# A change to a kernel

A Trainium2 kernel in raw Bass. Each change is traced through the code before it is run; then its result is given, and at the end why.

## The inputs

From the reference program:

~~~python
D_MODEL = 2048
BATCH = 1
SEQ = 256
DEPTH = 2
POOL_WIDTH = D_MODEL // 2
POOL_WINDOWS = (2, 4, 8, 16)
POOL_GROUP = POOL_WIDTH // len(POOL_WINDOWS)
HEAD_DIM = 128
N_HEADS = (D_MODEL - POOL_WIDTH) // HEAD_DIM
N_KV = 2
GROUP_SIZE = N_HEADS // N_KV
ATT_WIDTH = N_HEADS * HEAD_DIM
KV_WIDTH = N_KV * HEAD_DIM
CMP_LEN = 32
CMP_STRIDE = 16
SLC_LEN = 64
SLC_TOPK = 16
WIN = 512
Q_BLOCK = 128
SLC_Q_CHUNK = 32
D_FF = -(-8 * D_MODEL // (3 * 256)) * 256
IN_COLS = POOL_WIDTH + ATT_WIDTH + 6 * KV_WIDTH + 3 * N_HEADS
NORM_EPS = 1e-6
NEG_INF = -1e30
FORCE_BONUS = 1e3
kernel_name = "hymba_pool_nsa_alibi_adaln_block"
_drawn_inputs = setup_inputs
def setup_inputs(seed: int = 0) -> dict:
    key = jax.random.key(seed)
    ks = jax.random.split(key, 17)
    f32 = jnp.float32
    nrm = lambda k, shape, s: jax.random.normal(k, shape, f32) * s
    L = DEPTH
    return {
        "x": nrm(ks[0], (BATCH, SEQ, D_MODEL), 1.0),
        "c": nrm(ks[1], (BATCH, D_MODEL), 1.0),
        "w_ada": nrm(ks[2], (L, D_MODEL, 6 * D_MODEL), 0.5 * D_MODEL ** -0.5),
        "b_ada": nrm(ks[3], (L, 6 * D_MODEL), 0.02),
        "norm_g": 1.0 + nrm(ks[4], (L, 2, D_MODEL), 0.05),
        "w_in": nrm(ks[5], (L, D_MODEL, IN_COLS), D_MODEL ** -0.5),
        "q_gain": 1.0 + nrm(ks[6], (L, HEAD_DIM), 0.05),
        "k_gain": 1.0 + nrm(ks[7], (L, 3, HEAD_DIM), 0.05),
        "pe_cmp": nrm(ks[8], (L, 2, CMP_LEN, HEAD_DIM), 0.5),
        "w_cmp1": nrm(ks[9], (L, 2, CMP_LEN * HEAD_DIM, HEAD_DIM), (CMP_LEN * HEAD_DIM) ** -0.5),
        "w_cmp2": nrm(ks[10], (L, 2, HEAD_DIM, HEAD_DIM), HEAD_DIM ** -0.5),
        "w_pool": nrm(ks[11], (L, len(POOL_WINDOWS), POOL_GROUP, POOL_GROUP), POOL_GROUP ** -0.5),
        "pool_scale": 1.0 + nrm(ks[12], (L, POOL_WIDTH), 0.05),
        "w_out": nrm(ks[13], (L, D_MODEL, D_MODEL), D_MODEL ** -0.5),
        "w_gate_up": nrm(ks[14], (L, D_MODEL, 2 * D_FF), D_MODEL ** -0.5),
        "w_down": nrm(ks[15], (L, D_FF, D_MODEL), D_FF ** -0.5),
    }
def setup_inputs(seed=0):
    import zlib
    import numpy as np
    out = dict(_drawn_inputs(seed))
    spreads = {}
    factors = {'q_gain': 8.0, 'k_gain': 8.0, 'pool_scale': 4.175}
    for name, (base, spread) in spreads.items():
        noise = np.random.default_rng([zlib.crc32(name.encode()), seed]).standard_normal(out[name].shape)
        drawn = base * np.exp(spread * noise) if base else spread * noise
        out[name] = __import__('jax').numpy.asarray(drawn.astype(out[name].dtype))
    for name, factor in factors.items():
        out[name] = (out[name] * factor).astype(out[name].dtype)
    return out
~~~

## The kernel

This version passes the check below. Parts that the changes do not touch are left out, as marked.

~~~python
from collections import namedtuple
from contextlib import ExitStack
import numpy as np
import concourse.bass as bass
from concourse import mybir
ALU = mybir.AluOpType
ACT = mybir.ActivationFunctionType
F32 = mybir.dt.float32
F32R = mybir.dt.float32r
I32 = mybir.dt.int32
X = mybir.AxisListType.X
P = 128
D, T, DEPTH = 2048, 256, 2
TOKS = T // P
KT = D // P
POOL, HEADS, KV, DH = 1024, 8, 2, 128
# ... lines 17 to 19 left out
CMP_LEN, CMP_STRIDE = 32, 16
# ... lines 21 to 41 left out
TILES = T_MLP + PARTS * PART_TILES + LAST_TILES
# ... lines 43 to 77 left out
S_USE = ordered(
# ... lines 79 to 82 left out
M_USE = ordered(
# ... lines 84 to 86 left out
A_USE = ordered(
# ... lines 88 to 93 left out
B_USE = ordered(
# ... lines 95 to 156 left out
    last, out = {}, []
# ... lines 158 to 170 left out
        n, before = last.get(s, (0, None))
        out.append((s, n, before))
        last[s] = (n + 1, q)
# ... lines 174 to 189 left out
CV = {"pool_scale": 0, "q_gain": 8, "k_gain": 9, "pe": 12}
# ... lines 191 to 196 left out
K_OWN = K_FOLD + BLK
# ... lines 198 to 217 left out
def pool_matrices():
    out = np.zeros((P, len(POOL_WINDOWS), 3 * P), np.float32)
    t = np.arange(T)
    for i, w in enumerate(POOL_WINDOWS):
        count = np.minimum(t + 1, w)
        m = np.where((t[:, None] <= t[None, :]) & (t[:, None] > t[None, :] - w), 1.0 / count[None, :], 0.0)
        m = m - np.eye(T)
        out[:, i, :T] = m[:P]
        out[:, i, T:] = m[P:, P:]
# ... lines 227 to 237 left out
    def __init__(self, sem, per_layer, per_part=0, start=0):
        self.sem, self.per_layer, self.per_part, self.start = sem, per_layer, per_part, start
    def at(self, here, n):
        return here.value(n + self.start, self.per_layer, self.per_part)
class Bank:
    def __init__(self, tile, full, free):
        self.tile, self.full, self.free = tile, full, free
def build(nc, x_in, x_turned, stream, w_ada, vec, vec_all, c_row, const, gate_row, out):
    ctx = ExitStack()
    with ctx:
        def sb(name, shape, dt=F32):
            return ctx.enter_context(nc.sbuf_tensor(name, shape, dt))
        def count(name, per_layer=0, per_part=0, start=0):
            return Count(ctx.enter_context(nc.semaphore(name)), per_layer, per_part, start)
# ... lines 252 to 255 left out
        h_hi, h_lo = sb("h_hi", [P, KT, T], F32R), sb("h_lo", [P, KT, T], F32R)
        a_hi, a_lo = sb("a_hi", [P, PART_KT, T], F32R), sb("a_lo", [P, PART_KT, T], F32R)
# ... lines 258 to 261 left out
        mod = sb("mod", [P, 4, KT])
        half_sum, gate_col = sb("half_sum", [P, GROUP]), sb("gate_col", [P, KT])
        k_sb = sb("k_sb", [P, K_N])
        bufa = sb("bufa", [P, 2, 512])
        bufb = sb("bufb", [P, 2, 512])
        uc = sb("uc", [P, 1024])
        kT = sb("kT", [P, 2, KV, T])
# ... lines 269 to 271 left out
        pooledT = sb("pooledT", [P, 2, T])
# ... lines 273 to 295 left out
        ps = [ctx.enter_context(nc.psum_tensor(f"ps{b}", [P, 512], F32)) for b in range(8)]
# ... lines 297 to 299 left out
        bank_a = Bank(ps[5], count("a_full", a_uses, 3), count("a_free", a_uses, 3, 1))
        bank_b = Bank(ps[6], count("b_full", b_uses, 3), count("b_free", b_uses, 3, 1))
# ... lines 302 to 306 left out
        x_added, turned_landed = [count(f"x_added{n}") for n in range(4)], count("turned_landed")
        root_ready = count("root_ready", 1)
        squares_summed, first_staged, first_h = count("squares_summed"), count("first_staged"), count("first_h")
        cv_landed, nv_landed = count("cv_landed", 16), count("nv_landed")
        hi_ready = count("hi_ready", HALVES, PART_HALVES)
        lo_ready = count("lo_ready", HALVES, PART_HALVES)
        gemm_done = count("gemm_done", 2 * HALVES, 2 * PART_HALVES, 8)
        chunk_free = [count(f"chunk_free{b}", CHUNKS // 2, PART_CHUNKS // 2, 1) for b in range(4)]
# ... lines 315 to 321 stand in the diff
        squared = count("squared", 16, 0, 8)
        silu_done = count("silu_done", 12 * PARTS + 2 * LAST_UP, 12)
        ff_hi = count("ff_hi", 6 * PARTS + LAST_UP, 6)
        cond_ready = count("cond_ready")
        c_landed, ones_ready, c_spread = count("c_landed"), count("ones_ready"), count("c_spread")
        ada_summed = count("ada_summed")
        scale_ready = count("scale_ready")
# ... lines 329 to 334 left out
        dve_step = count("dve_step")
# ... lines 336 to 343 left out
        product = (bufa[:, 0], pooledT[:].rearrange("p k t -> p (k t)"))
# ... lines 345 to 356 left out
        def _(sp):
# ... lines 358 to 361 left out
            def load(n):
                s, cols = n % 4, tile_cols(n % TILES)
# ... lines 364 to 371 left out
                sp.dma_start(raw[s][:, 0:cols], flat[n, :, 0:cols]).then_inc(raw_landed[s].sem, 16)
# ... lines 373 to 402 left out
        def _(pool):
# ... lines 404 to 415 left out
            for layer in range(DEPTH):
                here.layer = layer
                for t in range(TILES):
                    if layer == 0 and t == T_U0:
                        pool.wait_ge(gemm_done.sem, gemm_done.start + 2 * UNSPLIT)
                        pool.wait_ge(h_ready.sem, 8)
# ... lines 422 to 425 left out
                    if layer == 0 and t == 45:
                        pool.wait_ge(bank_b.full.sem, bank_b.full.at(here, B_USE["heads 3"] + 1))
# ... lines 428 to 430 left out
                    if layer == 0 and t in X_AT:
                        n = X_AT.index(t)
                        cols = slice(n * 512, (n + 1) * 512)
                        pool.wait_ge(x_updated.sem, x_updated.at(here, 2 * n + 2))
                        pool.dma_start(x[:, :, cols], x_in.rearrange("(q p) d -> p q d", p=P)[:, :, cols],
                                       accum_op=ALU.add).then_inc(x_added[n].sem, 16)
# ... lines 437 to 440 left out
        def _(pe):
# ... lines 442 to 448 left out
            def window_chunk():
                return [(bank.tile, bank.free.sem, bank.free.at(here, uses["kv"]))
                        for bank, uses in ((bank_s, S_USE), (bank_m, M_USE))]
# ... lines 452 to 472 left out
            def tile(t, banks, rows, first, last, between=None, normed=None):
                passes = ((0, whi), (1, whi), (0, wlo)) if normed is None else ((0, whi), (0, wlo), (1, whi))
                for a in range(2):
                    if normed is not None:
                        pe.wait_ge(norm_hi.sem, norm_hi.at(here, normed + a + 1))
# ... lines 478 to 482 left out
                    for i, (low, w) in enumerate(passes):
                        if w is wlo:
                            pe.wait_ge(lo_ready.sem, lo_ready.at(here, half_of(t) + a + 1))
                        if low and normed is not None:
                            pe.wait_ge(h_ready.sem, h_ready.at(here, normed + a + 1))
# ... lines 488 to 510 left out
            def first_pair(which, t, chunks):
                meet, split = meeting(here.layer, which)[0], 8 * (which - 1)
                for tok in range(TOKS):
                    for i in range(2):
                        for a in range(2):
                            if tok == 0:
                                split_ready(t + i, a)
                            if i == 0:
# ... lines 519 to 521 left out
                                if tok == 0:
                                    pe.wait_ge(early_hi.sem, 2 * meet + a + 1)
                                else:
                                    pe.wait_ge(norm_hi.sem, norm_hi.at(here, split + a + 1))
                                s, cols = (half_of(t) + a) % 4, slice(tok * P, (tok + 1) * P)
# ... lines 527 to 533 left out
                                if tok == 0:
                                    pe.wait_ge(early_h.sem, 2 * meet + a + 1)
                                else:
                                    pe.wait_ge(h_ready.sem, h_ready.at(here, split + a + 1))
# ... lines 538 to 574 left out
            def norm_turn(which, j):
                bank, uses = (bank_a, A_USE) if j % 2 == 0 else (bank_b, B_USE)
                pe.wait_ge(bank.free.sem, bank.free.at(here, uses[f"norm{which} {j}"]))
# ... lines 578 to 590 left out
            def early_turn(layer, which, j):
                bank, uses = (bank_a, A_USE) if j == 0 else (bank_b, B_USE)
                meet, there = meeting(layer, which)[0], layer_of(layer)
                pe.wait_ge(bank.free.sem, bank.free.at(there, uses[f"norm{which} {j}"]))
                pe.wait_ge(early_staged.sem, 2 * meet + j + 1)
                turn_block(bank, j, 0).then_inc(early_turned.sem, 1)
# ... lines 597 to 600 left out
            def norm(which, t0, chunks):
# ... lines 602 to 623 left out
            def first_chunks(chunks):
# ... lines 625 to 643 left out
                pe.wait_ge(h_ready.sem, 8)
            def stage_turn(bank, use, st, tok, n, stage=None):
                stage = bufb[:, tok] if stage is None else stage
                pe.wait_ge(bank.free.sem, bank.free.at(here, use))
# ... lines 648 to 714 left out
            def kcmp_turn():
                pe.wait_ge(bank_a.free.sem, bank_a.free.at(here, A_USE["kcmp"]))
# ... lines 717 to 720 left out
            def cmp_scores(g):
                pe.wait_ge(bank_m.free.sem, bank_m.free.at(here, M_USE[f"cmp scores {g}"]))
                pe.wait_ge(bank_a.free.sem, bank_a.free.at(here, A_USE["kcmp"] + 1))
                pe.wait_ge(bank_a.free.sem, bank_a.free.at(here, A_USE[f"q {g}"] + 1))
                if g == 0:
                    pe.wait_ge(bank_b.free.sem, bank_b.free.at(here, B_USE["q 0"] + 1))
# ... lines 727 to 734 left out
            def scores(n):
                u, g, q, h, nk = step_of(n)
                pe.wait_ge(bank_s.free.sem, bank_s.free.at(here, S_USE[f"scores {n}"]))
                if n == 0:
                    pe.wait_ge(bank_a.free.sem, bank_a.free.at(here, A_USE["q 0"] + 1))
                    pe.wait_ge(bank_b.free.sem, bank_b.free.at(here, B_USE["q 0"] + 1))
                pe.matmul(bank_s.tile[:, 0:2 * nk], qT[:, q, h, :], kT[:, :, g, 0:nk], start=True,
                          stop=True).then_inc(bank_s.full.sem, 1)
            def probs_turn(n):
                u, g, q, h, nk = step_of(n)
                pe.wait_ge(bank_a.free.sem, bank_a.free.at(here, A_USE[f"probs {n}"]))
# ... lines 746 to 756 left out
            def head_out(n):
                u, g, q, h, nk = step_of(n)
                r = n % REP
                if r == 0:
                    pe.wait_ge(bank_b.free.sem, bank_b.free.at(here, B_USE[f"heads {u}"]))
                pe.wait_ge(bank_a.free.sem, bank_a.free.at(here, A_USE[f"probs {n}"] + 1))
# ... lines 763 to 769 left out
                if r == REP - 1:
                    pe.wait_ge(bank_s.free.sem, bank_s.free.at(here, S_USE[f"cmp probs {u}"] + 1))
                    pe.matmul(bank_b.tile[:], vcmp[:, g, :], pcT[:], start=False, stop=True)\
                        .then_inc(bank_b.full.sem, 1)
# ... lines 774 to 801 left out
            def mix(i):
                pe.wait_ge(bank_a.free.sem, bank_a.free.at(here, A_USE[f"mix {i}"]))
# ... lines 804 to 839 left out
            def mlp_part(o, ups, groups, last=False):
                t0, c0 = T_MLP + o * PART_TILES, C_MLP + o * PART_CHUNKS
                def use(k):
# ... lines 843 to 845 left out
                def turn(k):
                    pe.wait_ge(bank_of(k).free.sem, bank_of(k).free.at(here, use(k)))
# ... lines 848 to 850 left out
                    for i in range(2):
                        for tok in range(TOKS):
                            at = (i * TOKS + tok) * P
                            src = tok * 256 + i * P
# ... lines 855 to 864 left out
                for m in range(4 * ups, 4 * ups + (3 if last else 4) * groups):
                    n, g = divmod(m - 4 * ups, groups)
                    if n == 0:
                        for k in (2 * g, 2 * g + 1):
                            pe.wait_ge(bank_of(k).free.sem, bank_of(k).free.at(here, use(k) + 1))
# ... lines 870 to 873 left out
            pe.sem_inc(gemm_done.sem, 8)
            for b in range(4):
                pe.sem_inc(chunk_free[b].sem, 1)
            for bank in (bank_s, bank_m, bank_a, bank_b):
                pe.sem_inc(bank.free.sem, 1)
            pe.sem_inc(bank_b.full.sem, 4)
            pe.sem_inc(bank_b.free.sem, 4)
            for s in range(4):
                pe.sem_inc(raw_free[s].sem, T_Q0[0] // 4)
            pe.wait_ge(ones_ready.sem, 1)
            pe.wait_ge(c_landed.sem, 32)
            for i in range(4):
                pe.matmul(ps[i][:], pooledT[0:1, 0, 0:P], (bufa, bufb)[i // 2][0:1, i % 2, :], start=True, stop=True)\
# ... lines 887 to 889 left out
            for layer in range(DEPTH):
# ... lines 891 to 895 left out
                else:
                    norm(1, T_KV, chunks)
                for i, t in enumerate((*T_Q0, *T_Q1)):
                    if t == 24:
                        hidden_fold()
                        stage_turn(bank_a, A_USE["q 0"], ST_Q0, 0, 4)
                        stage_turn(bank_b, B_USE["q 0"], ST_Q0 + 1, 1, 4)
# ... lines 903 to 925 left out
                for n, tiles in enumerate(T_PASS1):
                    for i, t in enumerate(tiles):
                        attention_side(t)
                        if n == 0 and i == 0:
                            for j in (0, 1):
                                pe.wait_ge(bank_a.free.sem, bank_a.free.at(here, A_USE[f"mix {j}"] + 1))
                        if n == 0 and i == 1:
                            for u in (0, 1):
                                pe.wait_ge(bank_b.free.sem, bank_b.free.at(here, B_USE[f"heads {u}"] + 1))
                        tile(t, chunk(C_PASS1 + n), a_rows(2 * i), i == 0, i == 1, lambda t=t: middle(t))
                for n in range(3):
                    for i in range(2):
                        t = T_PASS2 + 2 * n + i
                        attention_side(t)
                        if n == 0 and i == 0:
                            for j in (2, 3):
                                pe.wait_ge(bank_a.free.sem, bank_a.free.at(here, A_USE[f"mix {j}"] + 1))
                        if n == 0 and i == 1:
                            for u in (2, 3):
                                pe.wait_ge(bank_b.free.sem, bank_b.free.at(here, B_USE[f"heads {u}"] + 1))
# ... lines 946 to 955 left out
        def _(act):
# ... lines 957 to 986 left out
            def copy_window():
                for tok, bank in enumerate((bank_s, bank_m)):
# ... lines 989 to 991 left out
                    act.sem_inc(bank.full.sem, 1)
# ... lines 993 to 995 left out
            def take(bank, use, dst, src, scale=1.0):
                act.wait_ge(bank.full.sem, bank.full.at(here, use + 1))
                act.activation(dst, src, ACT.Copy, scale=scale).then_inc(bank.free.sem, 1)
            def norm(which, t0):
                meet, old = meeting(here.layer, which)
                squares = 6 if which == 2 else 14
                updated = 14 if which == 2 else 16 + 8 * PARTS + 6
                bank_uses = ((bank_a, A_USE), (bank_b, B_USE))
# ... lines 1004 to 1007 left out
                def stage_block(j, tok):
                    return act.activation(bufb[:, j % 2, tok * 256:(tok + 1) * 256],
                                          x[:, tok, j * 256:(j + 1) * 256], ACT.Copy, scale=rs[:, tok:tok + 1])
                def stage(j):
                    stage_block(j, 0)
                    stage_block(j, 1).then_inc(norm_staged.sem, 1)
                def modulate(j, i, src, cols):
                    k = 2 * j + i
                    return act.activation(bufa[:, j % 2, i * T + cols.start:i * T + cols.stop],
# ... lines 1017 to 1022 stand in the diff
                square(squares, 3, 0, updated + 1, old)
                split_hi(t0, 0)
                split_hi(t0, 1)
                act.wait_ge(rs_of_block.sem, 2 * meet + 1)
                for j in range(2):
                    stage_block(j, 0).then_inc(early_staged.sem, 1)
# ... lines 1029 to 1038 stand in the diff
                act.wait_ge(rs_of_block.sem, 2 * meet + 2)
                for j in range(2):
                    stage_block(j, 1).then_inc(norm_staged.sem, 1)
                for j in range(8):
                    bank, uses = bank_uses[j % 2]
                    use = uses[f"norm{which} {j}"]
                    cols = slice(P, T) if j < 2 else slice(0, T)
                    if j % 2 == 0:
                        act.wait_ge(scale_ready.sem, mod_groups(here.layer, which, j))
                    if which == 2 and j == 2:
                        split_hi(t0 + 2, 0)
# ... lines 1050 to 1059 stand in the diff
                        split_hi(t0 + 2, 1)
                    for t in after.get(j, ()):
                        split_hi(t0 + t, 0)
                        split_hi(t0 + t, 1)
            def first_norm():
                act.wait_ge(turned_landed.sem, 16)
                for i in range(8):
                    if i >= 2:
# ... lines 1068 to 1070 left out
                for p in range(8):
                    act.wait_ge(first_staged.sem, p // 2 + 1)
                    act.wait_ge(scale_ready.sem, p + 1)
                    for k in (2 * p, 2 * p + 1):
                        act.activation(xT[:, k, :], xT[:, k, :], ACT.Identity, bias=mod[:, 0, k:k + 1],
                                       scale=mod[:, 1, k:k + 1]).then_inc(first_h.sem, 1)
                    act.wait_ge(first_h.sem, 2 * p + 2)
                    act.activation(h_hi[:, 2 * p:2 * p + 2, :].rearrange("p k t -> p (k t)"),
                                   xT[:, 2 * p:2 * p + 2, :].rearrange("p k t -> p (k t)"), ACT.Copy)\
                        .then_inc(norm_hi.sem, 1)
                act.sem_inc(norm_staged.sem, 8)
                act.sem_inc(hi_ready.sem, UNSPLIT)
# ... lines 1083 to 1088 left out
            def square(i, n, tok, updated, place=here):
                act.wait_ge(x_updated.sem, x_updated.at(place, updated))
                act.wait_ge(squared.sem, squared.at(place, i - 1))
                act.activation(h_hi[:, 8 + 2 * tok:10 + 2 * tok, :].rearrange("p k t -> p (k t)"),
                               x[:, tok, n * 512:(n + 1) * 512], ACT.Square,
                               accum_out=ssq[:, tok, n:n + 1]).then_inc(squared.sem, 1)
            def exp(n):
                u, g, q, h, nk = step_of(n)
                act.wait_ge(bank_s.free.sem, bank_s.free.at(here, S_USE[f"scores {n}"] + 1))
                for b in range(2):
                    row = bufa[:, n % 2, b * nk:(b + 1) * nk]
                    last = act.activation(row, row, ACT.Exp, scale=-1.0, bias=nmax[:, n % 2, b:b + 1],
                                          accum_out=sums[:, n % 2, b:b + 1])
                last.then_inc(exped.sem, 1)
            def weigh(n):
                nk = step_of(n)[4]
                act.wait_ge(fac_ready.sem, fac_ready.at(here, n + 1))
                for b in range(2):
                    row = bufa[:, n % 2, b * nk:(b + 1) * nk]
                    last = act.activation(row, row, ACT.Copy, scale=fac[:, n % 2, b:b + 1])
# ... lines 1109 to 1113 left out
            def heads_to_rows(u):
                g, q = u // TOKS, u % TOKS
                act.wait_ge(bank_b.full.sem, bank_b.full.at(here, B_USE[f"heads {u}"] + 1))
                dst = a_hi[:, 8:12, q * P:(q + 1) * P] if g == 0 else h_hi[:, 0:4, q * P:(q + 1) * P]
                act.activation(dst, bank_b.tile[:].rearrange("p (r t) -> p r t", r=REP), ACT.Copy)\
                    .then_inc(heads_hi.sem, 1)
            def mixed(i):
                act.wait_ge(bank_a.full.sem, bank_a.full.at(here, A_USE[f"mix {i}"] + 1))
                if i % 2 == 1:
                    act.sem_inc(raw_free[T_POOL[i // 2] % 4].sem, 1)
                for d in range(2):
                    k = 2 * i + d
                    last = act.activation(a_hi[:, k, :], bank_a.tile[:, d * T:(d + 1) * T], ACT.Copy,
                                          scale=cv[:, CV["pool_scale"] + k:CV["pool_scale"] + k + 1])
                last.then_inc(mix_hi.sem, 1)
            def period(t, nxt):
# ... lines 1130 to 1132 left out
                if t == 11:
                    copy_selected()
                    for tok, (bank, uses) in enumerate(((bank_a, A_USE), (bank_b, B_USE))):
                        take(bank, uses["kv 0"],
# ... lines 1137 to 1140 left out
                if t == 15:
                    act.wait_ge(bank_s.full.sem, bank_s.full.at(here, S_USE["logits"] + 1))
                    act.sem_inc(raw_free[T_GL % 4].sem, 1)
                    act.wait_ge(blocks_ready.sem, blocks_ready.at(here, 2))
                    act.activation(uc[:, 2 * P:4 * P], bank_s.tile[:, 0:T], ACT.Copy).then_inc(bank_s.free.sem, 1)
                    act.wait_ge(cv_landed.sem, cv_landed.at(here, 16))
                    take_keys(0)
                if t == 17:
                    act.wait_ge(bank_s.full.sem, bank_s.full.at(here, S_USE["gates turned"] + 1))
                    act.activation(gates[:].rearrange("p q h b -> p q (h b)"),
                                   bank_s.tile[:, 0:TOKS * BLK].rearrange("p (q n) -> p q n", q=TOKS)[:, :, 0:24],
                                   ACT.Exp, scale=-1.0).then_inc(bank_s.free.sem, 1)
                    take_keys(1)
                if t == 20:
                    copy_chunk(T_Q0[3], C_Q, lambda tok: bufb[:, tok, :],
                               lambda tok: qT[:, tok, 4:8].rearrange("p h t -> p (h t)"))
                    if here.layer == 0:
                        act.sem_inc(raw_free[T_Q0[3] % 4].sem, 1)
                if t == 22:
                    act.wait_ge(bank_m.full.sem, bank_m.full.at(here, M_USE["hidden"] + 1))
                    act.sem_inc(raw_free[T_CMP1[3] % 4].sem, 1)
                    take(bank_m, M_USE["hidden"], uc[:, 0:2 * P], bank_m.tile[:, 0:2 * P])
                if t == 24:
                    act.wait_ge(bank_m.full.sem, bank_m.full.at(here, M_USE["hidden turned"] + 1))
                    act.activation(hid[:].rearrange("p i n -> p (i n)"), bank_m.tile[:, 0:2 * BLK], ACT.Exp, scale=-1.0)\
                        .then_inc(hid_exp.sem, 1)
                    take_queries(0, ((bank_a, A_USE), (bank_b, B_USE)))
                if t == 27:
                    take(bank_a, A_USE["kcmp"], kcT[:, :, 0:NC],
                         bank_a.tile[:, 0:KV * P].rearrange("p (g c) -> p g c", g=KV)[:, :, 0:NC],
                         cv[:, CV["k_gain"]:CV["k_gain"] + 1])
                if t == 26:
                    copy_chunk(25, C_Q + 1, lambda tok: bufb[:, tok, :], lambda tok: uc[:, tok * 512:(tok + 1) * 512])
                    if here.layer == 0:
                        act.sem_inc(raw_free[T_Q1[3] % 4].sem, 1)
                if 1 <= m <= NSTEP:
                    n = m - 1
                    nk = step_of(n)[4]
                    take(bank_a, A_USE[f"probs {n}"], pT[:, n % 2, 0:2 * nk], bank_a.tile[:, 0:2 * nk])
# ... lines 1180 to 1199 left out
                if t == 28:
                    take_queries(1, ((bank_a, A_USE), (bank_s, S_USE)))
# ... lines 1202 to 1225 left out
            def take_cmp():
                act.wait_ge(bank_m.full.sem, bank_m.full.at(here, M_USE["cmp out"] + 1))
                act.sem_inc(raw_free[T_CMP2 % 4].sem, 1)
# ... lines 1229 to 1235 left out
            def take_cmp_probs(u):
                act.wait_ge(bank_s.full.sem, bank_s.full.at(here, S_USE[f"cmp probs {u}"] + 1))
                for r in range(REP):
                    last = act.activation(pcT[:, r * P:(r + 1) * P], bank_s.tile[:, 0:P], ACT.Copy,
                                          scale=k_sb[:, K_OWN + r:K_OWN + r + 1])
# ... lines 1241 to 1250 left out
            def mlp_part(o, ups, groups, last):
# ... lines 1252 to 1264 left out
                def rows(k):
                    bank, base = (bank_a, A_MLP) if k % 2 == 0 else (bank_b, B_MLP)
# ... lines 1267 to 1285 left out
            for i, part in enumerate((bufa, bufb)):
# ... lines 1287 to 1291 left out
            for layer in range(DEPTH):
# ... lines 1293 to 1295 left out
                else:
                    norm(1, 0)
# ... lines 1298 to 1300 left out
                norm(2, T_MLP)
# ... lines 1302 to 1308 left out
        def _(dve):
            here = Place()
            steps = [0]
            def step():
                steps[0] += 1
                return steps[0]
# ... lines 1315 to 1321 left out
            def ada_sums(halves):
                for q in halves:
# ... lines 1324 to 1333 left out
                    else:
                        which = (SH1, SC1, SH2, SC2).index(vec)
                        whole = mod[:, which, f:f + 1]
# ... lines 1337 to 1343 left out
                    dve.tensor_tensor_reduce(ada_buf[s], ada_buf[s], cond[:, a * ADA_K:(a + 1) * ADA_K], 1.0, start,
                                             ALU.mult, ALU.add, total).then_inc(ada_summed.sem, 1)
# ... lines 1346 to 1348 left out
                    if vec in (SC1, SC2):
                        b = NV_GAIN + (layer * 2 + (vec == SC2)) * KT + first
                        cols = mod[:, which, first:f + 1]
                        dve.wait_ge(ada_summed.sem, q + 1)
                        dve.scalar_tensor_tensor(cols, cols, 1.0, nv[:, b:b + g.n], ALU.add, ALU.mult)\
                            .then_inc(scale_ready.sem, 1)
            def rstd(v, width, done=None):
# ... lines 1356 to 1360 left out
                dve.tensor_scalar(v, v, 1.0 / width, EPS, ALU.mult, ALU.add).then_inc(dve_step.sem, 1)
                dve.wait_ge(dve_step.sem, step())
                inverse_root(v, y, e, done)
            def inverse_root(v, y, e, done):
                def then(i):
                    i.then_inc(dve_step.sem, 1)
                    dve.wait_ge(dve_step.sem, step())
                then(dve.tensor_scalar(y.bitcast(I32), v.bitcast(I32), -0.5, float(0x5f1ffff9), ALU.mult, ALU.add))
                then(dve.tensor_tensor(e, y, y, ALU.mult))
                then(dve.scalar_tensor_tensor(e, e, -0.375 * 0.703952253, v, ALU.mult, ALU.mult))
                then(dve.scalar_tensor_tensor(y, e, 0.375 * 0.703952253 * 2.38924456, y, ALU.add, ALU.mult))
                then(dve.tensor_tensor(e, y, y, ALU.mult))
                then(dve.scalar_tensor_tensor(e, e, 64.0 / 9.0, v, ALU.mult, ALU.mult))
                then(dve.scalar_tensor_tensor(e, e, -10.0 / 3.0, e, ALU.add, ALU.mult))
                last = dve.scalar_tensor_tensor(v, e, 5.0, y, ALU.add, ALU.mult)
# ... lines 1376 to 1379 left out
            def last_times(tok, t, c, place):
# ... lines 1381 to 1384 left out
                dve.tensor_tensor(product[tok], ps[b][:], gate[:, 1536:2048], ALU.mult)\
                    .then_inc(chunk_free[b].sem, 1)
            def last_plus(tok, c, place):
# ... lines 1388 to 1392 left out
                dve.tensor_tensor(xs, xs, product[tok], ALU.add).then_inc(x_updated.sem, 1)
            def norm(which, t0):
                meet, old = meeting(here.layer, which)
# ... lines 1396 to 1401 left out
                    after = {1: (2,), 2: (3,), 3: (4, 5), 4: (6,), 5: (7, 8), 6: (9,), 7: (10,)}
                def root_of(tok):
                    dve.wait_ge(squared.sem, squared.at(old, squares + tok + 1))
                    dve.scalar_tensor_tensor(rs[:, tok:tok + 1], ssq[:, tok, 3:4], 1.0 / D, part_mean[:, tok:tok + 1],
                                             ALU.mult, ALU.add).then_inc(dve_step.sem, 1)
                    dve.wait_ge(dve_step.sem, step())
                    inverse_root(rs[:, tok:tok + 1], root[:, tok:tok + 1], root_err[:, tok:tok + 1], rs_of_block)
                def low(j, cols):
# ... lines 1410 to 1416 stand in the diff
                last_plus(0, c, old)
                dve.wait_ge(squared.sem, squared.at(old, squares))
                dve.tensor_reduce(part_mean, ssq[:, :, 0:3], X, ALU.add).then_inc(dve_step.sem, 1)
                dve.wait_ge(dve_step.sem, step())
                dve.tensor_scalar(part_mean, part_mean, 1.0 / D, EPS, ALU.mult, ALU.add).then_inc(dve_step.sem, 1)
                dve.wait_ge(dve_step.sem, step())
                root_of(0)
                split_lo(t0, 0)
                split_lo(t0, 1)
                early_low(0)
                last_times(1, t, c, old)
                early_low(1)
                last_plus(1, c, old)
                split_lo(t0 + 1, 0)
                root_of(1)
                split_lo(t0 + 1, 1)
# ... lines 1433 to 1440 stand in the diff
                        split_lo(t0 + n, 0)
                        split_lo(t0 + n, 1)
                        if which == 1 and n < 10:
                            ada_sums(ADA_SUMS.get((here.layer, t0 + n), ()))
                    if which == 2 and j < 7:
                        ada_sums(ADA_SUMS.get((here.layer, t0 + j), ()))
            def first_norm():
                def staged(g):
                    four = xT[:, 4 * g:4 * g + 4, :]
                    dve.tensor_tensor(four, four, root_row.unsqueeze(1).to_broadcast([P, 4, T]), ALU.mult)\
                        .then_inc(first_staged.sem, 1)
                def low(p):
                    dve.wait_ge(norm_hi.sem, p + 1)
                    pair = slice(2 * p, 2 * p + 2)
                    dve.tensor_tensor(h_lo[:, pair, :].rearrange("p k t -> p (k t)"),
                                      xT[:, pair, :].rearrange("p k t -> p (k t)"),
                                      h_hi[:, pair, :].rearrange("p k t -> p (k t)").bitcast(F32), ALU.subtract)\
                        .then_inc(h_ready.sem, 1)
                root_row, guess, err = bufa[:, 0, 0:T], bufa[:, 0, T:2 * T], bufa[:, 1, 0:T]
                ada_sums(range(4))
                dve.wait_ge(bank_a.full.sem, 4)
                dve.tensor_scalar(root_row, bank_a.tile[:, 0:T], 1.0 / D, EPS, ALU.mult, ALU.add)\
# ... lines 1463 to 1468 left out
                for p in range(1, 8):
# ... lines 1470 to 1473 left out
                    low(p - 1)
                low(7)
                dve.sem_inc(lo_ready.sem, UNSPLIT)
            def scale_heads(by, tok, rows, n):
                heads = rows.rearrange("p (n d) -> p n d", n=n)
                part = rows.shape[0]
                dve.tensor_tensor(heads, heads, by[0:part, tok, 0:n].unsqueeze(2).to_broadcast([part, n, DH]),
                                  ALU.mult).then_inc(stage_ready.sem, 1)
# ... lines 1482 to 1492 left out
            def steepen(g):
                by = k_sb[:, K_UP + REP * g:K_UP + REP * (g + 1)].unsqueeze(1).to_broadcast([P, TOKS, REP])
                if g == 1:
                    dve.tensor_tensor(ss[:], ss[:], by, ALU.mult).then_inc(root_ready.sem, 1)
                    return
                dve.tensor_tensor(ss[:], ss[:], by, ALU.mult).then_inc(dve_step.sem, 1)
                dve.wait_ge(dve_step.sem, step())
# ... lines 1500 to 1502 left out
            def blocks(i):
                if i == 0:
                    dve.wait_ge(bank_a.free.sem, bank_a.free.at(here, A_USE["kv 0"] + 1))
                    dve.wait_ge(bank_b.free.sem, bank_b.free.at(here, B_USE["kv 0"] + 1))
                src = uc[:, i * 512:(i + 1) * 512].rearrange("p (g c s) -> p g c s", g=KV, s=CMP_STRIDE)
                blk = (bufa, pT)[i][:].rearrange("p a b -> p (a b)")
                dve.memset(blk[:, KV * NC * CMP_LEN:BLK * CMP_LEN], 0.0)
                dst = blk[:, 0:KV * NC * CMP_LEN].rearrange("p (g c s) -> p g c s", g=KV, s=CMP_LEN)
                for a in range(2):
                    o = CV["pe"] + i * CMP_LEN + a * CMP_STRIDE
                    pe_cols = cv[:, o:o + CMP_STRIDE].unsqueeze(1).to_broadcast([P, NC, CMP_STRIDE])
                    for g in range(KV):
                        last = dve.tensor_tensor(dst[:, g, :, a * CMP_STRIDE:(a + 1) * CMP_STRIDE],
                                                 src[:, g, a:a + NC, :], pe_cols, ALU.add)
                last.then_inc(blocks_ready.sem, 1)
            def sigmoid_gates():
                dve.wait_ge(bank_s.free.sem, bank_s.free.at(here, S_USE["gates turned"] + 1))
                rows = gates[:].rearrange("p q h b -> p q (h b)")
                dve.tensor_scalar(rows, rows, 1.0, None, ALU.add).then_inc(dve_step.sem, 1)
                dve.wait_ge(dve_step.sem, step())
                dve.reciprocal(rows, rows).then_inc(dve_step.sem, 1)
                dve.wait_ge(dve_step.sem, step())
            def silu_hidden():
                rows = hid[:].rearrange("p i n -> p (i n)")
                dve.wait_ge(hid_exp.sem, hid_exp.at(here, 1))
                dve.tensor_scalar(rows, rows, 1.0, None, ALU.add).then_inc(dve_step.sem, 1)
                dve.wait_ge(dve_step.sem, step())
                dve.reciprocal(rows, rows).then_inc(dve_step.sem, 1)
                dve.wait_ge(dve_step.sem, step())
                for i in range(2):
                    both = [r.rearrange("p (g c) -> p g c", g=KV).unsqueeze(2).to_broadcast([P, KV, REP, NC])
                            for r in (bank_m.tile[:, i * BLK:i * BLK + KV * NC], hid[:, i, 0:KV * NC])]
                    last = dve.tensor_tensor(hid_wide[:, i].rearrange("p (g r c) -> p g r c", g=KV, r=REP),
                                             both[0], both[1], ALU.mult)
# ... lines 1537 to 1542 left out
            def cmp_bias(g):
                use = M_USE[f"cmp scores {g}"]
# ... lines 1545 to 1547 left out
                dve.wait_ge(bank_m.full.sem, bank_m.full.at(here, use + 1))
                dve.tensor_tensor(scored, bank_m.tile[:, 0:n].rearrange("p (q r c) -> p q r c", q=TOKS, r=REP),
                                  far.unsqueeze(2).to_broadcast([P, TOKS, REP, NC]), ALU.add)\
                    .then_inc(bank_m.free.sem, 1)
                dve.wait_ge(bank_m.free.sem, bank_m.free.at(here, use + 1))
                slopes = k_sb[:, K_DOWN + REP * g:K_DOWN + REP * (g + 1)]
                dve.tensor_tensor(scored, scored, slopes.unsqueeze(1).unsqueeze(3).to_broadcast([P, TOKS, REP, NC]),
                                  ALU.mult).then_inc(dve_step.sem, 1)
                dve.wait_ge(dve_step.sem, step())
                dve.tensor_reduce(m8[:], pc[g], X, ALU.max, negate=True).then_inc(dve_step.sem, 1)
                dve.wait_ge(dve_step.sem, step())
                dve.tensor_tensor(pc[g], pc[g], m8[:].unsqueeze(2).to_broadcast([P, 8, NC]), ALU.add)\
                    .then_inc(cmp_biased.sem, 1)
            def cmp_scale(g):
                dve.wait_ge(cmp_exped.sem, cmp_exped.at(here, g + 1))
                dve.tensor_reduce(f8[:], pc[g], X, ALU.add).then_inc(dve_step.sem, 1)
                dve.wait_ge(dve_step.sem, step())
                dve.reciprocal(f8[:], f8[:]).then_inc(dve_step.sem, 1)
                dve.wait_ge(dve_step.sem, step())
                f8v = f8[:].rearrange("p (q r) -> p q r", q=TOKS)
                dve.tensor_tensor(f8v, f8v, gates[:, :, REP * g:REP * (g + 1), 0], ALU.mult)\
                    .then_inc(dve_step.sem, 1)
                dve.wait_ge(dve_step.sem, step())
                dve.tensor_scalar(f8[:, 0:REP], f8[:, 0:REP], k_sb[:, K_SEEN:K_SEEN + 1], None, ALU.mult)\
                    .then_inc(dve_step.sem, 1)
                dve.wait_ge(dve_step.sem, step())
                dve.tensor_tensor(pc[g], pc[g], f8[:].unsqueeze(2).to_broadcast([P, 8, NC]), ALU.mult)\
                    .then_inc(cmp_ready.sem, 1)
            def bias(n):
                u, g, q, h, nk = step_of(n)
                use = S_USE[f"scores {n}"]
                if n >= 2:
                    dve.wait_ge(bank_a.full.sem, bank_a.full.at(here, A_USE[f"probs {n - 2}"] + 1))
                dve.wait_ge(bank_s.full.sem, bank_s.full.at(here, use + 1))
# ... lines 1582 to 1587 left out
            def scale(n):
# ... lines 1589 to 1592 left out
                dve.reciprocal(fac[:, n % 2], sums[:, n % 2, :]).then_inc(dve_step.sem, 1)
                dve.wait_ge(dve_step.sem, step())
                dve.tensor_tensor(fac[:, n % 2], fac[:, n % 2], gates[:, q, h, 1:3], ALU.mult)\
                    .then_inc(fac_ready.sem, 1)
            def heads_to_rows(u):
# ... lines 1598 to 1601 left out
                dve.tensor_tensor(lo[:, r0:r0 + 4, q * P:(q + 1) * P],
                                  bank_b.tile[:].rearrange("p (r t) -> p r t", r=REP),
                                  hi[:, r0:r0 + 4, q * P:(q + 1) * P].bitcast(F32), ALU.subtract)\
                    .then_inc(bank_b.free.sem, 1)
# ... lines 1606 to 1614 left out
            def into_x(m, t, c, n, buf):
                if m in (0, 8):
                    dve.wait_ge(gate_landed.sem, 16 * (2 * here.layer + (m == 8) + 1))
                if here.layer == 0 and m < 4:
                    if m % 2 == 0:
                        dve.wait_ge(ada_summed.sem, X_FREE[m // 2])
                    for tok in range(TOKS):
                        b = chunk_bank(c, tok)
                        dve.wait_ge(gemm_done.sem, gemm_done.at(here, 2 * half_of(t) + 2 + tok + 1))
                        dve.tensor_tensor(x[:, tok, n * 512:(n + 1) * 512], ps[b][:], gate[:, n * 512:(n + 1) * 512],
                                          ALU.mult).then_inc(chunk_free[b].sem, 1)
# ... lines 1626 to 1628 left out
                    dve.sem_inc(x_updated.sem, 2)
# ... lines 1630 to 1637 left out
                for tok in range(TOKS):
# ... lines 1639 to 1643 left out
                    dve.tensor_tensor(xs, xs, buf[:, tok, :], ALU.add).then_inc(x_updated.sem, 1)
# ... lines 1645 to 1699 left out
            def mlp_part(o, ups, groups, last):
                t0, c0 = T_MLP + o * PART_TILES, C_MLP + o * PART_CHUNKS
                tiles = 4 * (ups + groups)
                def times_up(k):
# ... lines 1704 to 1706 left out
                    for tok in range(TOKS):
                        dve.wait_ge(silu_done.sem, silu_done.at(here, 12 * o + 2 * k + tok + 1))
                        b = chunk_bank(c0 + k, tok)
                        dve.tensor_tensor(bufb[:, k % 2, tok * 256:(tok + 1) * 256],
                                          bufa[:, k % 2, tok * 256:(tok + 1) * 256], ps[b][:, 256:512],
                                          ALU.mult).then_inc(chunk_free[b].sem, 1)
# ... lines 1713 to 1800 left out
        for cols in pairs:
# ... lines 1802 to 1837 left out
~~~

## The check

Each version is built for the chip and then run in the instruction-level simulator with its race detector on. The run must end, and the outputs must be finite and agree with the reference within bounds. A version can fail by a data race, a semaphore race, a deadlock, NaN or inf, wrong values, a read of memory that it has not written, or a refusal by the build. The simulator fills memory that was never written with NaN and refuses most reads of bytes that still belong to an earlier tile. The race detector takes semaphore waits and drains, with what follows from them, as order. Queue order serves between TensorE's matmuls and transposes, except in the row-tile case below; on another engine it does not order a compute instruction's write after an earlier compute instruction's read, whatever the distance. It also counts as data races, when nothing orders them, two engines on one PSUM bank and 32-partition quadrant, reads included; two matmuls from different row tiles of one tiling mode into one bank and quadrant; and two Pool instructions in which different Q7 cores both read or both write the same 16 partitions, the cores being counted from each operand's start partition. A wait on an engine's compute instruction covers its earlier compute instructions. Most reads of SBUF or PSUM bytes last written under another tensor's name are refused, padding included.

## Change 1, to the kernel above

~~~diff
--- before.py
+++ after.py
@@ -315,7 +315,7 @@
         stage_ready = count("stage_ready", STAGES)
         rs_ready, norm_staged = count("rs_ready"), count("norm_staged", 16)
         rs_of_block = count("rs_of_block")
-        early_staged, early_turned, early_scaled = count("early_staged"), count("early_turned"), count("early_scaled")
+        early_staged, early_turned = count("early_staged"), count("early_turned")
         early_hi, early_h = count("early_hi"), count("early_h")
         norm_hi, h_ready = count("norm_hi", 16), count("h_ready", 16)
         x_updated = count("x_updated", 16 + 8 * PARTS + 8, 8)
@@ -1017,6 +1017,11 @@
                                           src[:, i * T + cols.start:i * T + cols.stop],
                                           ACT.Identity, bias=mod[:, 2 * which - 2, k:k + 1],
                                           scale=mod[:, 2 * which - 1, k:k + 1])
+                def scaled_high(j, i, src, cols):
+                    k = 2 * j + i
+                    return act.activation(h_hi[:, k, cols], src[:, i * T + cols.start:i * T + cols.stop],
+                                          ACT.Identity, bias=mod[:, 2 * which - 2, k:k + 1],
+                                          scale=mod[:, 2 * which - 1, k:k + 1])
                 def high(j, cols):
                     return act.activation(h_hi[:, 2 * j:2 * j + 2, cols],
                                           bufa[:, j % 2, :].rearrange("p (k t) -> p k t", k=2)[:, :, cols], ACT.Copy)
@@ -1029,10 +1034,8 @@
                 act.wait_ge(scale_ready.sem, mod_groups(here.layer, which, 0))
                 for j in range(2):
                     act.wait_ge(early_turned.sem, 2 * meet + j + 1)
-                    modulate(j, 0, bank_uses[j][0].tile, slice(0, P))
-                    modulate(j, 1, bank_uses[j][0].tile, slice(0, P)).then_inc(early_scaled.sem, 1)
-                    act.wait_ge(early_scaled.sem, 2 * meet + j + 1)
-                    high(j, slice(0, P)).then_inc(early_hi.sem, 1)
+                    scaled_high(j, 0, bank_uses[j][0].tile, slice(0, P))
+                    scaled_high(j, 1, bank_uses[j][0].tile, slice(0, P)).then_inc(early_hi.sem, 1)
                 split_hi(t0 + 1, 0)
                 square(squares + 1, 3, 1, updated + 2, old)
                 split_hi(t0 + 1, 1)
@@ -1050,10 +1053,14 @@
                     if j >= 2:
                         act.wait_ge(h_ready.sem, h_ready.at(here, 8 * (which - 1) + j - 1))
                     act.wait_ge(bank.full.sem, bank.full.at(here, use + 1))
-                    modulate(j, 0, bank.tile, cols)
-                    modulate(j, 1, bank.tile, cols).then_inc(bank.free.sem, 1)
-                    act.wait_ge(bank.free.sem, bank.free.at(here, use + 1))
-                    high(j, cols).then_inc(norm_hi.sem, 1)
+                    if j < 2:
+                        scaled_high(j, 0, bank.tile, cols)
+                        scaled_high(j, 1, bank.tile, cols).then_inc(norm_hi.sem, 1)
+                    else:
+                        modulate(j, 0, bank.tile, cols)
+                        modulate(j, 1, bank.tile, cols).then_inc(bank.free.sem, 1)
+                        act.wait_ge(bank.free.sem, bank.free.at(here, use + 1))
+                        high(j, cols).then_inc(norm_hi.sem, 1)
                     if j + 2 < 8:
                         stage(j + 2)
                     if which == 2 and j == 2:
@@ -1410,7 +1417,17 @@
                     return dve.tensor_tensor(h_lo[:, 2 * j:2 * j + 2, cols],
                                              bufa[:, j % 2, :].rearrange("p (k t) -> p k t", k=2)[:, :, cols],
                                              h_hi[:, 2 * j:2 * j + 2, cols].bitcast(F32), ALU.subtract)
+                def modulate(j, cols):
+                    src = (bank_a, bank_b)[j].tile
+                    for i in range(2):
+                        k, at = 2 * j + i, slice(i * T + cols.start, i * T + cols.stop)
+                        last = dve.tensor_scalar(bufa[:, j, at], src[:, at], mod[:, 2 * which - 1, k:k + 1],
+                                                 mod[:, 2 * which - 2, k:k + 1], ALU.mult, ALU.add)
+                    last.then_inc(dve_step.sem, 1)
+                    dve.wait_ge(dve_step.sem, step())
                 def early_low(j):
+                    dve.wait_ge(early_turned.sem, 2 * meet + j + 1)
+                    modulate(j, slice(0, P))
                     dve.wait_ge(early_hi.sem, 2 * meet + j + 1)
                     low(j, slice(0, P)).then_inc(early_h.sem, 1)
                 last_times(0, t, c, old)
@@ -1433,8 +1450,16 @@
                 for j in range(8):
                     if which == 2 and j == 2:
                         split_lo(t0 + 2, 0)
-                    dve.wait_ge(norm_hi.sem, norm_hi.at(here, 8 * (which - 1) + j + 1))
-                    low(j, slice(P, T) if j < 2 else slice(0, T)).then_inc(h_ready.sem, 1)
+                    if j < 2:
+                        bank, uses = ((bank_a, A_USE), (bank_b, B_USE))[j]
+                        dve.wait_ge(bank.full.sem, bank.full.at(here, uses[f"norm{which} {j}"] + 1))
+                        modulate(j, slice(P, T))
+                        dve.wait_ge(norm_hi.sem, norm_hi.at(here, 8 * (which - 1) + j + 1))
+                        dve.sem_inc(bank.free.sem, 1)
+                        low(j, slice(P, T)).then_inc(h_ready.sem, 1)
+                    else:
+                        dve.wait_ge(norm_hi.sem, norm_hi.at(here, 8 * (which - 1) + j + 1))
+                        low(j, slice(0, T)).then_inc(h_ready.sem, 1)
                     if which == 2 and j == 2:
                         split_lo(t0 + 2, 1)
                     for n in after.get(j, ()):
~~~

### Trace

1. The hunks in order.
- Hunk 1 drops the semaphore `early_scaled`.
- Hunk 2 adds ScalarE `scaled_high`: Identity with bias and scale, read from a PSUM bank, written straight to `h_hi[:, k, cols]` (F32R).
- Hunk 3, early part of ScalarE `norm`: two `scaled_high` on `bank_a`/`bank_b` (ps[5], ps[6]), columns 0:128, replace `modulate`, the `early_scaled` wait and `high`; `early_hi` is raised by the second.
- Hunk 4, ScalarE main loop: for j < 2, two `scaled_high` on columns 128:256 raise `norm_hi`; the `bank.free` increment and wait go.
- Hunk 5 adds VectorE `modulate`: `tensor_scalar` from `bank_a`/`bank_b` into `bufa[:, j, at]`, with `dve_step`; `early_low` waits on `early_turned` and calls it.
- Hunk 6, VectorE main loop: for j < 2, a wait on `bank.full`, `modulate` on 128:256, the `norm_hi` wait, `sem_inc(bank.free)`, then `low`.

2. Operand legality. `scaled_high` reads PSUM and writes an F32R SBUF tile through an activation; `heads_to_rows` on ScalarE writes `a_hi`/`h_hi` from `bank_b.tile`, and `mixed` does so with a pointer scale, so the form is built already. Shapes: output `h_hi[:, k, cols]` is [128, 128], source `src[:, i*256 + 0 : i*256 + 128]` is [128, 128]. VectorE `tensor_scalar` has one tensor input from PSUM and two fp32 pointer scalars from `mod`; the Trainium skill, "PSUM — Partial Sum Buffer", allows one PSUM tensor input and does not count pointer scalars. Both scalars share one dtype. Nothing here invites a refusal, and no tile is added.

3. Indices. For which = 1, scale is `mod[:, 1, k]` and bias `mod[:, 0, k]`; for which = 2, rows 3 and 2. VectorE computes `src * mod[2*which-1] + mod[2*which-2]`, the same affine map as ScalarE's Identity. For j = 0, k = 0, 1; for j = 1, k = 2, 3. `at` is 0:128 and 256:384 early, 128:256 and 384:512 in the main loop, which are the columns that `low` reads through `rearrange("p (k t) -> p k t", k=2)[:, :, cols]`. `low` forms `bufa - h_hi`, so hi plus lo gives VectorE's value even where the two engines round differently. The values agree.

4. Semaphore counts. `early_scaled` loses both its increment and its wait. `early_hi` still gets one increment per j, `norm_hi` one per j, eight per norm. `bank.free` for j < 2 moves from ScalarE to VectorE, one per use, so totals such as `use + 1` keep their meaning. `dve_step` is incremented once and waited with `step()` once per `modulate`, so its counter stays matched. No deadlock appears: TensorE's wait for `norm{which} 2` on `bank_a.free` is met by VectorE's increment at j = 0, which needs `bank_a.full` and `norm_hi`, both raised without that free.

5. The early part, trip j = 0, first meeting (take meet = 0). TensorE: `turn_block(bank, j, 0).then_inc(early_turned.sem, 1)` sets `early_turned` to 1 after writing ps[5]. ScalarE: `act.wait_ge(early_turned.sem, 2 * meet + j + 1)` waits for 1, then reads `bank_a.tile[:, 0:128]` and `[:, 256:384]` on all 128 partitions. VectorE in `early_low(0)`: `dve.wait_ge(early_turned.sem, 2 * meet + j + 1)` waits for 1, then `modulate(0, slice(0, P))` reads `bank_a.tile[:, 0:128]` and `[:, 256:384]` on all 128 partitions. Question: does anything order these two reads of ps[5]?

6. VectorE side: the wait `dve.wait_ge(early_hi.sem, 2 * meet + j + 1)` comes after `modulate`, so it orders `low` behind ScalarE, not the PSUM read. The last ScalarE event that VectorE waits on before `early_low(0)` in the printed lines is `squared` in `root_of(0)`, raised by `square(squares, 3, 0, ...)`; `split_lo(t0, 0)` and `split_lo(t0, 1)` pair with `split_hi(t0, a)` (bodies left out), and both of those ScalarE calls stand before the staging and before `scaled_high`. Through TensorE, `early_turned` carries ScalarE's `stage_block` via `early_staged`, also earlier than `scaled_high`. So VectorE's read is not after ScalarE's.

7. ScalarE side: before `scaled_high(0, ...)` it waits on `rs_of_block` (VectorE's `root_of(0)`, before `early_low(0)`), `scale_ready` at `mod_groups(here.layer, which, 0)` and `early_turned`. `scale_ready` is raised in `ada_sums`, and no `ada_sums` call stands between `early_low(0)` and the main loop, so the awaited increment precedes VectorE's read. ScalarE's read is not after VectorE's either. The Trainium skill, "PSUM — Partial Sum Buffer", states that a ScalarE read with a VectorE read on one bank and quadrant collides, whatever the columns, and the check counts two engines on one bank and quadrant as a race, reads included. Both engines read all four quadrants of ps[5] with no order: a data race.

8. Trip j = 1. `early_turned` reaches 2; ScalarE reads ps[6], and VectorE's `early_low(1)` waits for 2 and reads ps[6]. By then VectorE has waited `early_hi` at 1, which covers only ScalarE's j = 0 pair. Its wait for `early_hi` at 2 again follows `modulate`. The same conflict recurs on `bank_b`.

9. Main loop, j = 0 and 1. Both engines wait `bank.full` at `use + 1`; ScalarE reads columns 128:256 and 384:512, VectorE reads the same. VectorE's `norm_hi` wait at `8*(which-1) + j + 1` follows `modulate`. ScalarE's prior wait on `rs_of_block` at `2*meet + 2` covers VectorE up to `root_of(1)`, hence the early reads but not these. Two more unordered pairs per norm, and `norm` runs as `norm(2, T_MLP)` in each layer and `norm(1, 0)` in the later one.

10. Remaining places. VectorE's new read of `mod[:, .., k]`: `mod` is written on VectorE, and in the early part no printed VectorE wait on `scale_ready` precedes it, though the `dve_step` waits in `root_of(0)` cover earlier VectorE instructions. `bufa[:, 0]` is `product[0]`, read by `last_plus(0)` before the `dve_step` waits, so the new write follows it. ScalarE's `modulate` at j = 2 writes `bufa[:, 0]` after `h_ready` at `8*(which-1) + 1`, which covers `low(0)`. `sem_inc(bank.free)` follows both the `dve_step` wait and the `norm_hi` wait, so both readers have finished before TensorE rewrites the bank. The new write to `h_hi[:, 0:4]` follows the same ScalarE waits that preceded `high`, less the self-wait, which ordered only `bufa`.

11. Weighing. The build, the counts and the arithmetic hold. The unordered ScalarE and VectorE reads of `bank_a` in `early_low(0)` exist on every schedule, since the only cross wait, `early_hi`, stands after VectorE's read. This is met at the first call of `norm`, ahead of the repeats in steps 8 and 9. The forecast is a data race, as a PSUM bank conflict on ps[5].

Verdict before the run: it fails with a data race (chance of passing: 3 in 100).

### Result

The version failed with a data race.

~~~text
PsumBankConflict: PSUM bank conflict (core 0): Activation READ(ps5) and the earlier DVE READ(ps5) both use PSUM bank 5, partitions 0-31, and nothing orders them: the earlier instruction is DVE instruction #619 and engine Activation is only synchronized with DVE instructions through #615.
Prior Instruction I-16844 : DVE TensorScalarPtr out=[dt.float32@bufa_set+256:[[1024, 128], [1, 128]]] in=[dt.float32@ps5_set+256:[[512, 128], [1, 128]], dt.float32@mod_set+49:[[64, 128], [1, 1]], dt.float32@mod_set+33:[[64, 128], [1, 1]]] op0=AluOpType.mult reverse0=False op1=AluOpType.add reverse1=False apply_transpose=False is_tensor_scalar_addr=False is_scalar_tensor_tensor=False is_tensor_tensor_scan=False negate_second_output=False  update:S[dve_step]++1
Current Instruction I-13354 : ACT Activation wait:S[early_turned]>=1 out=[dt.float32r@h_hi_set:[[4096, 128], [1, 128]]] in=[dt.float32@ps5_set:[[512, 128], [1, 128]], dt.float32@mod_set+32:[[64, 128], [1, 1]], dt.float32@mod_set+48:[[64, 128], [1, 1]], 0] func=ActivationFunctionType.Identity 
~~~

## Trying a fix

Steps 5 to 7 found this: DVE #619 is the i = 1 read in `early_low(0)`, which = 2, unordered with ScalarE's first `scaled_high`, synchronized only through #615. The repair moves `modulate` behind the `early_hi` wait, and behind `norm_hi` for step 9's pairs.

~~~diff
--- before.py
+++ after.py
@@ -1428,6 +1428,6 @@
                 def early_low(j):
                     dve.wait_ge(early_turned.sem, 2 * meet + j + 1)
+                    dve.wait_ge(early_hi.sem, 2 * meet + j + 1)
                     modulate(j, slice(0, P))
-                    dve.wait_ge(early_hi.sem, 2 * meet + j + 1)
                     low(j, slice(0, P)).then_inc(early_h.sem, 1)
                 last_times(0, t, c, old)
@@ -1454,6 +1454,6 @@
                         bank, uses = ((bank_a, A_USE), (bank_b, B_USE))[j]
                         dve.wait_ge(bank.full.sem, bank.full.at(here, uses[f"norm{which} {j}"] + 1))
+                        dve.wait_ge(norm_hi.sem, norm_hi.at(here, 8 * (which - 1) + j + 1))
                         modulate(j, slice(P, T))
-                        dve.wait_ge(norm_hi.sem, norm_hi.at(here, 8 * (which - 1) + j + 1))
                         dve.sem_inc(bank.free.sem, 1)
                         low(j, slice(P, T)).then_inc(h_ready.sem, 1)
~~~

Each VectorE read now follows both ScalarE reads of its bank. Early VectorE reads precede `rs_of_block`, which ScalarE awaits before raising `norm_staged`; the left-out `norm_turn` likely waits on that before writing. `sem_inc(bank.free)` still follows both readers, and no count changes. Each ScalarE hi read needs nothing from the `modulate` moved behind it, so no new cycle appears. The remaining risk is a hidden conflict over `bufa` or a left-out dependency, which weighs little. Chance of passing: 85 in 100.

The patched version passed the check.

The pass bears out the cause, though nothing was run on a chip. It also shows that TensorE's next write to each bank is ordered after the early VectorE reads; whether the wait in `norm_turn` that the forecast called likely gives that order stands in left-out lines. The patch cures the fault by serializing the reads, and keeps the change's direct write to `h_hi`. It gives up the overlap of `modulate` with `scaled_high` on one bank. No run tested the main-loop hunk alone, so its need rests on step 9. No further printed place needs mending.

## Why change 1 failed

The check's rule decides: two engines on one PSUM bank and quadrant conflict unless ordered, reads included, whatever the columns. In the original kernel VectorE's `low` read only SBUF, so ScalarE was the one reader of the bank here. On a chip, results would be at risk where the two reads overlapped in time: the Trainium skill, "PSUM — Partial Sum Buffer", reports error 1004 and wrong data (not run on a chip).

The trace in hindsight. Steps 5 to 7 decided it, and they hold. The message confirms the bank, the meeting and step 11's first call of `norm`, and shows that the build accepted both new operand forms of step 2. It also settles step 6, which rested on the left-out bodies of `split_lo` and `split_hi`, and step 7, which rested on the left-out `mod_groups`: neither ordered the pair. The failing run did not reach the repeats of steps 8 and 9; the patched version does not have them, since both waits stand ahead of `modulate`. Its pass also agrees with the count and deadlock reasoning of step 4 and the `bufa` order of step 10.

To carry over. When a change brings a second engine to a PSUM bank and 32-partition quadrant, to read or to write, check that waits, direct or through other engines, order one access after the other has completed. A shared wait on the matmul's semaphore orders neither reader against the other, and reading different columns does not lift the need for order.
